# A change to a kernel

A Trainium2 kernel in Tile. Each change is traced through the code before it is run; then its result is given, and at the end why.

## The inputs

From the reference program:

~~~python
D_MODEL = 1024
BATCH = 1
SEQ = 512
DEPTH = 2
GRID_W = 64
CTX_LEN = 256
CHUNK = 64
RMS_EPS = 1e-6
MIX_W = D_MODEL
GLA_W = MIX_W // 4
GLA_HEAD_V = 64
GLA_HEADS = GLA_W // GLA_HEAD_V
GLA_HEAD_K = GLA_HEAD_V // 2
GLA_KDIM = GLA_HEADS * GLA_HEAD_K
GLA_RANK = 16
GLA_GATE_TAU = 16.0
SSD_W = MIX_W // 2
SSD_HEAD_DIM = 64
SSD_HEADS = SSD_W // SSD_HEAD_DIM
SSD_GROUPS = 2
SSD_STATE = 128
SSD_CONV_W = 5
SSD_CONV_CH = SSD_W + 2 * SSD_GROUPS * SSD_STATE
RET_W = MIX_W - GLA_W - SSD_W
RET_HEAD_DIM = 64
RET_HEADS = RET_W // RET_HEAD_DIM
ROPE_BASE = 10000.0
GLA_COLS = 2 * GLA_KDIM + 2 * GLA_W + 2 * GLA_RANK
SSD_COLS = SSD_W + SSD_CONV_CH + 2 * SSD_HEADS
RET_COLS = 4 * RET_W
IN_COLS = GLA_COLS + SSD_COLS + RET_COLS
FFN_HIDDEN = -(-8 * D_MODEL // (3 * 256)) * 256
kernel_name = "hybrid_gla_ssd_retention_dit_block"
_drawn_inputs = setup_inputs
def setup_inputs(seed: int = 0) -> dict:
    key = jax.random.key(seed)
    ks = jax.random.split(key, 24)
    f32 = jnp.float32
    nrm = lambda k, shape, s: jax.random.normal(k, shape, f32) * s
    gain = lambda k, shape: 1.0 + 0.05 * jax.random.normal(k, shape, f32)
    D = D_MODEL
    dt = jnp.exp(jax.random.uniform(ks[17], (DEPTH, 2, SSD_HEADS), f32)
                 * (math.log(0.1) - math.log(0.001)) + math.log(0.001))
    return {
        "x": nrm(ks[0], (BATCH, SEQ, D), 1.0),
        "c": nrm(ks[1], (BATCH, D), 1.0),
        "ctx": nrm(ks[2], (BATCH, CTX_LEN, D), 1.0),
        "c_ctx": nrm(ks[3], (D,), 1.0),
        "ada_w": nrm(ks[4], (DEPTH, D, 6 * D), D ** -0.5),
        "ada_b": nrm(ks[5], (DEPTH, 6 * D), 0.02),
        "norm_mix_pre": gain(ks[6], (DEPTH, D)),
        "norm_mix_post": gain(ks[7], (DEPTH, D)),
        "norm_ffn_pre": gain(ks[8], (DEPTH, D)),
        "norm_ffn_post": gain(ks[9], (DEPTH, D)),
        "w_in": nrm(ks[10], (DEPTH, D, IN_COLS), D ** -0.5),
        "w_out": nrm(ks[11], (DEPTH, MIX_W, D), MIX_W ** -0.5),
        "gla_gate_up": nrm(ks[12], (DEPTH, 2, GLA_RANK, GLA_KDIM), GLA_RANK ** -0.5),
        "gla_gate_b": nrm(ks[13], (DEPTH, 2, GLA_KDIM), 0.1),
        "gla_norm": gain(ks[14], (DEPTH, GLA_W)),
        "ssd_conv_w": nrm(ks[15], (DEPTH, SSD_CONV_W, SSD_CONV_CH), SSD_CONV_W ** -0.5),
        "ssd_conv_b": nrm(ks[16], (DEPTH, SSD_CONV_CH), 0.02),
        "ssd_dt_bias": dt + jnp.log(-jnp.expm1(-dt)),
        "ssd_a_log": jnp.log(jax.random.uniform(ks[18], (DEPTH, 2, SSD_HEADS), f32, 1.0, 16.0)),
        "ssd_d": gain(ks[19], (DEPTH, SSD_HEADS)),
        "ssd_norm": gain(ks[20], (DEPTH, SSD_W)),
        "ret_norm": gain(ks[21], (DEPTH, RET_W)),
        "ffn_w13": nrm(ks[22], (DEPTH, D, 2 * FFN_HIDDEN), D ** -0.5),
        "ffn_w2": nrm(ks[23], (DEPTH, FFN_HIDDEN, D), FFN_HIDDEN ** -0.5),
    }
def setup_inputs(seed=0):
    import zlib
    import numpy as np
    out = dict(_drawn_inputs(seed))
    spreads = {}
    factors = {'gla_gate_b': 2.769,
     'gla_norm': 3.218,
     'ssd_conv_b': 4.548,
     'ssd_d': 8.0,
     'ret_norm': 3.39}
    for name, (base, spread) in spreads.items():
        noise = np.random.default_rng([zlib.crc32(name.encode()), seed]).standard_normal(out[name].shape)
        drawn = base * np.exp(spread * noise) if base else spread * noise
        out[name] = __import__('jax').numpy.asarray(drawn.astype(out[name].dtype))
    for name, factor in factors.items():
        out[name] = (out[name] * factor).astype(out[name].dtype)
    return out
~~~

## The kernel

This version passes the check below. Parts that the changes do not touch are left out, as marked.

~~~python
from contextlib import ExitStack
import numpy as np
import concourse.bacc as bacc
import concourse.bass as bass
import concourse.tile as tile
from concourse import mybir
from concourse._compat import with_exitstack
from concourse.bass_utils import run_bass_kernel_spmd
F32 = mybir.dt.float32
F32R = mybir.dt.float32r
U8 = mybir.dt.uint8
AF = mybir.ActivationFunctionType
ALU = mybir.AluOpType
AX = mybir.AxisListType
PSUM = bass.MemoryType.PSUM
DRAM = bass.MemoryType.DRAM
D = 1024
TL, TC = 512, 256
T = TL + TC
NL = 2
FF = 2816
NF = FF // 128
EPS = 1e-6
LAT = (0, TL)
CTX = (TL, TC)
LEVELS = [64, 32, 16, 8, 4, 2, 1]
C_SSD, C_RET = 800, 2352
def _constants():
# ... lines 29 to 51 left out
    cols = np.tile(np.arange(64), TL // 64).astype(np.float32)
# ... lines 53 to 70 left out
CST, COFF, MSK = _constants()
NC0 = sum(COFF[k][1] for k in ("ident", "sel2"))
@with_exitstack
def tile_backbone(ctx: ExitStack, tc: tile.TileContext, a: dict, out: bass.AP, dbg=None):
    nc = tc.nc
    V, S, G, PE, DMA = nc.vector, nc.scalar, nc.gpsimd, nc.tensor, nc.sync
    dbg = dbg or {}
    pp = ctx.enter_context(tc.tile_pool(name="pp", bufs=1))
    wp = ctx.enter_context(tc.tile_pool(name="wp", bufs=2))
    dp = ctx.enter_context(tc.tile_pool(name="dp", bufs=1, space=DRAM))
    psm = ctx.enter_context(tc.tile_pool(name="psm", bufs=2, space=PSUM))
    psx = ctx.enter_context(tc.tile_pool(name="psx", bufs=5, space=PSUM))
    psa = ctx.enter_context(tc.tile_pool(name="psa", bufs=1, space=PSUM))
    def mm():
        return psm.tile([128, 512], F32, tag="mm", name="mm")
    def px():
        return psx.tile([128, 512], F32, tag="px", name="px")
    def pt(pool, tag, shape, dt=F32, bufs=None):
        kw = {} if bufs is None else {"bufs": bufs}
        return pool.tile(shape, dt, tag=tag, name=tag, **kw)
    def pool(name, bufs=1, side="left"):
        return tc.tile_pool(name=name, bufs=bufs, side=side, reuse_waits="tile")
    st_ = ctx.enter_context(ExitStack())
    sp = st_.enter_context(pool("start", side="right"))
    cst = pt(pp, "cst", [128, CST.shape[1]])
    crow = pt(sp, "crow", [16, 128])
# ... lines 97 to 101 left out
    def C(k, shape=None, **ax):
        o, n = COFF[k]
        v = cst[:, o:o + n]
        return v.rearrange(shape, **ax) if shape else v
# ... lines 106 to 167 left out
    def ada_chunk(ap, l, ch, nraw=2):
        kind, sub = divmod(ch, 4)
        c0 = 256 * ch
        raws = []
        for kq in range(2):
            raw = pt(ap, "araw", [128, 4, 256], bufs=nraw)
            DMA.dma_start(raw, kblk(a["ada_w"][l, 512 * kq:512 * kq + 512, c0:c0 + 256]))
            raws.append(raw)
        ps = psa.tile([128, 512], F32, tag="pa", name="pa") if ap is wp else px()
        for kq in range(2):
            for g in range(4):
                PE.matmul(ps[32 * g:32 * g + 32, 0:256], sil[:, 4 * kq + g, :], raws[kq][:, g, :],
                          start=kq == 0, stop=kq == 1)
        row = pt(ap, "arow", [128, 256], bufs=2)
        S.copy(row, ps[:, 0:256])
        if kind in (2, 5):
            w = 0 if kind == 2 else 1
            PE.matmul(ps[:2, 256:512], sel2, row, start=True, stop=True)
            ab = pt(ap, "arow", [2, 256], bufs=2)
            DMA.dma_start(ab, a["ada_b"][l:l + 1, c0:c0 + 256].to_broadcast([2, 256]))
            V.tensor_tensor(ab, ab, ps[:2, 256:512], ALU.add)
            DMA.dma_start(gts[l, w, :, 256 * sub:256 * sub + 256], ab)
            return
        k = {0: 0, 1: 1, 3: 2, 4: 3}[kind]
        for j in range(2):
            PE.matmul(ps[:, 256 + 2 * j:258 + 2 * j], row[:, 128 * j:128 * j + 128], sel2,
                      start=True, stop=True)
        ks = slice(2 * sub, 2 * sub + 2)
        dst = modc[l][:, k, :, ks]
        bias = cols[l][:, 74 + 8 * k + 2 * sub:76 + 8 * k + 2 * sub].unsqueeze(1).to_broadcast([128, 2, 2])
        V.tensor_tensor(dst, ps[:, 256:260].rearrange("p (j r) -> p r j", r=2), bias, ALU.add)
        if k in (1, 3):
            o = (0 if k == 1 else 8) + 2 * sub
            nw = cols[l][:, o:o + 2]
            V.scalar_tensor_tensor(dst, dst, 1.0, nw.unsqueeze(1).to_broadcast([128, 2, 2]), ALU.add, ALU.mult)
    def kblk(src):
        return src.rearrange("(k p) n -> p k n", p=128)
    def rstd(np_, src, n, scale, eps):
        t = pt(np_, "rs", [128, 4], bufs=6)[:, :n]
        V.tensor_scalar(t, src, scale, eps, ALU.mult, ALU.add)
        G.tensor_tensor(t, t, half[:, :n], ALU.pow)
        return t
    def mean_sq(np_, pieces):
        ss = pt(np_, "ss", [128, 2], bufs=4)
        o = 0
        sq = pt(np_, "y", [128, D])
        for i, pc in enumerate(pieces):
            n = pc.shape[1]
            S.activation(sq[:, o:o + n], pc, AF.Square, scale=1.0 / 32, accum_out=ss[:, i:i + 1])
            o += n
        t = pt(np_, "rs", [128, 4], bufs=6)[:, :1]
        if len(pieces) == 2:
            V.tensor_scalar(t, ss[:, 0:1], ss[:, 1:2], EPS, ALU.add, ALU.add)
        else:
            V.tensor_scalar_add(t, ss[:, 0:1], EPS)
        G.tensor_tensor(t, t, half[:, :1], ALU.pow)
        return t
    def pre_norm(np_, l, k, tb, x):
        r = 0 if tb < 4 else 1
        rs = mean_sq(np_, [x])
        xn = pt(np_, "xn", [128, D])
        V.tensor_scalar_mul(xn, x, rs)
        for j in range(2):
            ps = px()
            h = pt(np_, "hh", [128, 4, 128])
            for q in range(4):
                kb = 4 * j + q
                PE.transpose(ps[:, 128 * q:128 * q + 128], xn[:, 128 * kb:128 * kb + 128], ident)
            for q in range(4):
                kb = 4 * j + q
                V.tensor_scalar(h[:, q], ps[:, 128 * q:128 * q + 128],
                                modc[l][:, k + 1, r, kb:kb + 1], modc[l][:, k, r, kb:kb + 1],
                                ALU.mult, ALU.add)
            sl = (slice(None), slice(4 * j, 4 * j + 4), slice(128 * tb, 128 * tb + 128))
            S.copy(hT[0][sl], h)
            G.tensor_tensor(hT[1][sl], h, hTf[0][sl], ALU.subtract)
    def post_norm(np_, tb, pieces, xin, gw, dst):
        rs = mean_sq(np_, pieces)
        x = pt(np_, "x", [128, D], bufs=2)
        DMA.dma_start(x, xin)
        y = pt(np_, "y", [128, D])
        o = 0
        for pc in pieces:
            n = pc.shape[1]
            V.scalar_tensor_tensor(y[:, o:o + n], pc, rs, gw[:, o:o + n], ALU.mult, ALU.mult)
            o += n
        V.tensor_tensor(x, x, y, ALU.add)
        DMA.dma_start(dst, x)
        return x
    def load_gw(gp, np_, l, w, rs_):
        gw = pt(gp, "gw", [128, 2, D], bufs=1)
        wpt = pt(np_, "xn", [128, D])
        src = a["norm_mix_post"] if w == 0 else a["norm_ffn_post"]
        DMA.dma_start(wpt, src[l:l + 1, :].to_broadcast([128, D]))
        for r in rs_:
            DMA.dma_start(gw[:, r], gts[l, w, r:r + 1, :].to_broadcast([128, D]))
            G.tensor_tensor(gw[:, r], gw[:, r], wpt, ALU.mult)
        return gw
    specs = []
    state = {"next": 0, "units": {}}
    def add(name, shape, srcs, prem=None, hook=None):
        specs.append((name, shape, srcs, prem, hook))
        return len(specs) - 1
    def load(i, hp=None, tag=None):
        name, shape, srcs, prem, hook = specs[i]
        n = int(np.prod(shape[1:]))
        dims = " ".join(f"d{j}" for j in range(len(shape) - 1))
        kw = {f"d{j}": shape[j + 1] for j in range(len(shape) - 1)}
        rs = f"p ({dims}) -> p {dims}"
        hp = hp or wp
        lo = pt(hp, "wlo", [128, 2048], F32R)[:, :n].rearrange(rs, **kw)
        hi = pt(hp, "whi", [128, 2048], F32R)[:, :n].rearrange(rs, **kw)
        raw = pt(wp, "raw", [128, 2048], bufs=1)[:, :n].rearrange(rs, **kw)
        if hook:
            hook(raw)
        for dsl, src in srcs:
            DMA.dma_start(raw[dsl], src)
        if prem is not None:
            for kb in range(shape[1]):
                w = cols[prem][:, 66 + kb:67 + kb]
                S.activation(hi[:, kb], raw[:, kb], AF.Copy, scale=w)
                V.scalar_tensor_tensor(lo[:, kb], raw[:, kb], w, hi.bitcast(F32)[:, kb], ALU.mult, ALU.subtract)
        else:
            S.copy(hi, raw)
            V.tensor_tensor(lo, raw, hi.bitcast(F32), ALU.subtract)
        state["units"][i] = (hi, lo)
    def get(i, ahead=1):
        while state["next"] <= min(i + ahead, len(specs) - 1):
            j = state["next"]
            if specs[j][0] == "wo" and j > i:
                break
            load(j)
            state["next"] += 1
        return state["units"].pop(i)
    allsl = slice(None)
    def w_unit(name, src, c0, n, prem=None):
        return add(name, [128, 8, n], [((allsl,), kblk(src[:, c0:c0 + n]))], prem)
    U = [dict() for _ in range(NL)]
    GROUPS = [2, 4, 4, 4, 4, 4]
    for l in range(NL):
        wi = a["w_in"][l]
        u = U[l]
        u["small"] = add("small", [128, 8, 80],
                         [((allsl, allsl, slice(0, 32)), kblk(wi[:, 768:800])),
                          ((allsl, allsl, slice(64, 80)), kblk(wi[:, 2336:2352]))],
                         hook=lambda raw: G.memset(raw[:, :, 32:64], 0.0))
        u["xbc"] = {j: w_unit("xbc", wi, 1312 + 256 * j, 256) for j in (2, 3, 0, 1)}
        u["z"] = [w_unit("z", wi, 800 + 256 * j, 256) for j in range(2)]
        u["gqk"] = w_unit("gqk", wi, 0, 256)
        u["gv"] = w_unit("gv", wi, 256, 256)
        u["rq"] = w_unit("rq", wi, C_RET, 256)
        u["rk"] = w_unit("rk", wi, C_RET + 256, 256)
        u["rv"] = w_unit("rv", wi, C_RET + 512, 256)
        u["gr"] = w_unit("gr", wi, 512, 256)
        u["rg"] = w_unit("rg", wi, C_RET + 768, 256)
        u["wo"] = [w_unit("wo", a["w_out"][l], 256 * j, 256, l) for j in range(4)]
        u["w13"], u["w2"] = {}, {}
        w13 = a["ffn_w13"][l]
        def add13(f):
            u["w13"][f] = add("w13", [128, 8, 2, 128],
                              [((allsl, allsl, 0), kblk(w13[:, 128 * f:128 * f + 128])),
                               ((allsl, allsl, 1), kblk(w13[:, FF + 128 * f:FF + 128 * f + 128]))])
        f0, nxt = 0, 0
        for gi, gn in enumerate(GROUPS):
            top = min(f0 + gn + (1 if gi + 1 < len(GROUPS) else 0), NF)
            while nxt < top:
                add13(nxt)
                nxt += 1
            u["w2"][gi] = [add("w2", [128, gn, 512],
                               [((allsl,), kblk(a["ffn_w2"][l, 128 * f0:128 * (f0 + gn),
                                                            512 * j:512 * j + 512]))])
                           for j in range(2)]
            f0 += gn
    def gemm3(ps, lhs, rhs, n):
        hi, lo = lhs
        rh, rl = rhs
        for k in range(n):
            for p, (x, y) in enumerate(((hi, rh), (hi, rl), (lo, rh))):
                PE.matmul(ps, x(k), y(k), start=(k == 0 and p == 0), stop=(k == n - 1 and p == 2))
    def gemm_a(unit, csl, m, seg):
        t0, n = seg
        ps = mm()
        w = [(lambda k, t=t: t[:, k][:, csl]) for t in unit]
        h = [(lambda k, t=t: t[:, k, t0:t0 + n]) for t in hT]
        gemm3(ps[:m, :n], w, h, 8)
        return ps
    def gemm_b(ps, unit, tb, nk=8):
        h = [(lambda k, t=t: t[:, k, 128 * tb:128 * tb + 128]) for t in hT]
        w = [(lambda k, t=t: t[:, k]) for t in unit]
        gemm3(ps, h, w, nk)
    def bc(ap, n):
        return ap.unsqueeze(2).to_broadcast([ap.shape[0], ap.shape[1], n])
    with pool("n0") as n0:
        xa = pt(n0, "xa", [128, 6, D])
        xT = pt(n0, "xT", [128, 8, T])
        for tb in range(6):
            src = a["x"][0] if tb < 4 else a["ctx"][0]
            DMA.dma_start(xa[:, tb], src[128 * (tb % 4):128 * (tb % 4) + 128, :])
        for tb in range(6):
            x = xa[:, tb]
            rs = mean_sq(n0, [x])
            V.tensor_scalar_mul(x, x, rs)
            for j in range(2):
                ps = px()
                for q in range(4):
                    PE.transpose(ps[:, 128 * q:128 * q + 128], x[:, 512 * j + 128 * q:512 * j + 128 * q + 128],
                                 ident)
                dst = xT[:, 4 * j:4 * j + 4, 128 * tb:128 * tb + 128]
                (S.copy if j == 0 else V.tensor_copy)(dst, ps.rearrange("p (k f) -> p k f", f=128))
        for i in range(4):
            ada_chunk(n0, 0, i, 8)
            ada_chunk(n0, 0, 4 + i, 8)
            for kb in (2 * i, 2 * i + 1):
                for r, (t0, n) in enumerate((LAT, CTX)):
                    V.tensor_scalar(xT[:, kb, t0:t0 + n], xT[:, kb, t0:t0 + n], modc[0][:, 1, r, kb:kb + 1],
                                    modc[0][:, 0, r, kb:kb + 1], ALU.mult, ALU.add)
                S.copy(hT[0][:, kb], xT[:, kb])
                (G if kb % 2 else V).tensor_tensor(hT[1][:, kb], xT[:, kb], hTf[0][:, kb], ALU.subtract)
    load_params(1)
    mskf = pt(sp, "mskf", list(MSK.shape))
    DMA.dma_start(mskf, a["msk"])
    G.tensor_copy(msk, mskf)
    st_.close()
    for l in range(NL):
        last = l == NL - 1
        u = U[l]
        cl = cols[l]
        segs_all = [LAT, CTX]
        segs_out = [LAT] if last else [LAT, CTX]
        tbs_all = [4, 5, 0, 1, 2, 3]
        tbs_out = [0, 1, 2, 3] if last else tbs_all
        mx = ctx.enter_context(ExitStack())
        Ms = mx.enter_context(pool(f"Ms{l}", side="right"))
        gx = ctx.enter_context(ExitStack())
        M = gx.enter_context(pool(f"M{l}", side="right"))
        gqk = pt(M, "gqk", [128, 2, T])
        GG = pt(M, "GG", [128, 2, T])
        def proj_b(nm, tbs, evac):
            un = get(u[nm])
            for tb in tbs:
                ps = mm()
                gemm_b(ps[:, :256], un, tb)
                evac(tb, ps[:, :256])
        with pool(f"Z{l}", side="right") as Zp, pool(f"S{l}") as Sp:
            z = pt(Zp, "z", [128, 6, 512])
            CB = pt(Sp, "CB", [128, 4, T])
            xs = pt(Sp, "xs", [128, 6, 512])
            dtc = pt(Sp, "dtc", [128, 6, 16])
            gcol = pt(Sp, "gcol", [128, 6, 16])
            eG = pt(Sp, "eG", [128, 6, 16])
            decx = pt(Sp, "decx", [128, 6, 16])
            wcol = pt(Sp, "wcol", [128, 6, 16])
            with pool(f"Sa{l}") as Sa:
                un = get(u["small"])
                lr = pt(Sa, "lr", [32, T])
                dtx = pt(Sa, "dtx", [80, T])
                dte = pt(Sa, "dte", [80, T])
                R = slice(64, 80)
                gup = pt(Sa, "gup", [32, 2, 128])
                G.memset(gup, 0.0)
                for d in range(2):
                    DMA.dma_start(gup[16 * d:16 * d + 16, d], a["gla_gate_up"][l, d])
                for t0, n in segs_all:
                    ps = gemm_a(un, slice(0, 80), 80, (t0, n))
                    S.copy(lr[:, t0:t0 + n], ps[0:32, :n])
                    S.activation(dtx[R, t0:t0 + n], ps[R, :n], AF.Identity, bias=dtb[l][R, 0:1])
                    S.activation(dte[R, t0:t0 + n], ps[R, :n], AF.Abs, bias=dtb[l][R, 0:1])
                S.activation(dte[R], dte[R], AF.Exp, scale=-1.0)
                dtu = pt(Sa, "dtu", [80, T])
                V.tensor_scalar_add(dtu[R], dte[R], 1.0)
                gz = []
                for d in range(2):
                    zz = pt(Sa, f"gz{d}", [128, T])
                    ee = pt(Sa, f"ge{d}", [128, T])
                    for t0, n in segs_all:
                        ps = px()
                        PE.matmul(ps[:, :n], gup[:, d], lr[:, t0:t0 + n], start=True, stop=True)
                        S.activation(zz[:, t0:t0 + n], ps[:, :n], AF.Identity, bias=cl[:, 64 + d:65 + d])
                        S.activation(ee[:, t0:t0 + n], ps[:, :n], AF.Abs, bias=cl[:, 64 + d:65 + d])
                    S.activation(ee, ee, AF.Exp, scale=-1.0)
                    gz.append((zz, ee))
                dtl = pt(Sa, "dtl", [80, T])
                tc.keep_in_program_order(S.activation(dtl[R], dtu[R], AF.Ln))
                for d in range(2):
                    zz, ee = gz[d]
                    tc.keep_in_program_order(S.activation(ee, ee, AF.Ln, bias=1.0))
                    V.scalar_tensor_tensor(zz, zz, 0.0, ee, ALU.min, ALU.subtract)
                V.scalar_tensor_tensor(dtu[R], dtu[R], -1.0, dte[R], ALU.add, ALU.subtract)
                V.tensor_tensor(dtl[R], dtl[R], dtu[R], ALU.subtract)
                V.scalar_tensor_tensor(dtl[R], dtx[R], 0.0, dtl[R], ALU.max, ALU.add)
                V.tensor_scalar_mul(dtx[R], dtl[R], dtb[l][R, 1:2])
                for tb in range(6):
                    s_ = slice(128 * tb, 128 * tb + 128)
                    V.tensor_tensor_scan(dte[R, s_], ones[R], dtx[R, s_], 0.0, ALU.mult, ALU.add)
                    V.tensor_tensor_scan(dtu[R, s_][:, ::-1], ones[R], dtx[R, s_][:, ::-1], 0.0,
                                         ALU.mult, ALU.add)
                    V.tensor_tensor_scan(GG[:, 0, s_], ones, gz[0][0][:, s_], 0.0, ALU.mult, ALU.add)
                    V.tensor_tensor_scan(GG[:, 1, s_][:, ::-1], ones, gz[1][0][:, s_][:, ::-1], 0.0,
                                         ALU.mult, ALU.add)
                DMA.dma_start(gds[l][0:8, :], dte[64:72, :])
                DMA.dma_start(gds[l][8:16, :], dtu[72:80, :])
                pc, pg = px(), px()
                for tb in range(6):
                    s_ = slice(128 * tb, 128 * tb + 128)
                    for q, srct in enumerate((dtl, dte, dtu)):
                        o = 48 * tb + 16 * q
                        PE.transpose(pc[:, o:o + 16], srct[R, s_], ident[R, 64:80])
                rh = pt(Sa, "rh", [80, 2, 6, 16])
                idb = ident[R, 64:80].unsqueeze(1).to_broadcast([16, 6, 16])
                V.tensor_tensor(rh[R, 0], idb, dte[R].rearrange("p (b t) -> p b t", t=128)[:, :, 127:128]
                                .to_broadcast([16, 6, 16]), ALU.mult)
                V.tensor_tensor(rh[R, 1], idb, dtu[R].rearrange("p (b t) -> p b t", t=128)[:, :, 0:1]
                                .to_broadcast([16, 6, 16]), ALU.mult)
                PE.matmul(pg[:, :192], ones[R], rh[R].rearrange("p a b c -> p (a b c)"),
                          start=True, stop=True)
                pcv = pc[:, :288].rearrange("p (b q r) -> p b q r", q=3, r=16)
                pgv = pg[:, :192].rearrange("p (q b r) -> p q b r", q=2, r=16)
                V.tensor_copy(dtc, pcv[:, :, 0])
                for d in range(2):
                    r_ = slice(8 * d, 8 * d + 8)
                    V.tensor_copy(gcol[:, :, r_], pcv[:, :, 1 + d, r_])
                    V.tensor_copy(decx[:, :, r_], pgv[:, d, :, r_])
                V.tensor_tensor(wcol, decx, gcol, ALU.subtract)
                S.activation(wcol, wcol, AF.Exp)
                V.tensor_tensor(wcol, wcol, dtc, ALU.mult)
                S.activation(eG, gcol, AF.Exp)
                S.activation(decx, decx, AF.Exp)
            with pool(f"Sc{l}") as Sa:
                xpb = [pt(Sa, f"xp{j}", [128, T + 8]) for j in range(2)]
                for xp in xpb:
                    G.memset(xp[:, 0:2], 0.0)
                    G.memset(xp[:, 514:518], 0.0)
                    G.memset(xp[:, 774:776], 0.0)
                for fb in (4, 5, 6, 7, 0, 1, 2, 3):
                    if fb % 2 == 0:
                        un = get(u["xbc"][fb // 2])
                    segs = segs_out if fb >= 6 else segs_all
                    w = 772 if CTX in segs else 512
                    xp = xpb[fb % 2]
                    for t0, n in segs:
                        ps = gemm_a(un, slice(128 * (fb % 2), 128 * (fb % 2) + 128), 128, (t0, n))
                        o = 2 if t0 == 0 else 518
                        S.copy(xp[:, o:o + n], ps[:, :n])
                    acc = pt(Sa, "acc", [128, T + 4], bufs=2)
                    cw = lambda k: cl[:, 16 + 8 * k + fb:17 + 8 * k + fb]
                    V.tensor_scalar(acc[:, :w], xp[:, 0:w], cw(0), cl[:, 56 + fb:57 + fb], ALU.mult, ALU.add)
                    for k in range(1, 5):
                        V.scalar_tensor_tensor(acc[:, :w], xp[:, k:k + w], cw(k), acc[:, :w],
                                               ALU.mult, ALU.add)
                    th = pt(Sa, "th", [128, T + 4], bufs=2)
                    S.activation(th[:, :w], acc[:, :w], AF.Tanh)
                    dst = CB[:, fb - 4] if fb >= 4 else pt(Sa, "xf", [128, T], bufs=2)
                    for t0, n in segs:
                        o = 0 if t0 == 0 else 516
                        V.scalar_tensor_tensor(dst[:, t0:t0 + n], th[:, o:o + n], 1.0, acc[:, o:o + n],
                                               ALU.add, ALU.mult)
                    if fb < 4:
                        ps = [px(), px()]
                        for tb in range(6):
                            PE.transpose(ps[tb // 4][:, 128 * (tb % 4):128 * (tb % 4) + 128],
                                         dst[:, 128 * tb:128 * tb + 128], ident)
                        fs = slice(128 * fb, 128 * fb + 128)
                        S.copy(xs[:, 0:4, fs], ps[0].rearrange("p (b f) -> p b f", f=128))
                        S.copy(xs[:, 4:6, fs], ps[1][:, :256].rearrange("p (b f) -> p b f", f=128))
            for j in range(2):
                un = get(u["z"][j])
                for tb in tbs_out:
                    ps = mm()
                    gemm_b(ps[:, :256], un, tb)
                    S.copy(z[:, tb, 256 * j:256 * j + 256], ps[:, :256])
            with pool(f"Sb{l}") as Sb, tc.high_priority(offset=330):
                def ssd_state(tb, d, cur):
                    pst, pstb = px(), px()
                    for g in range(2):
                        PE.transpose(pstb[:, 128 * g:128 * g + 128], CB[:, g, 128 * tb:128 * tb + 128], ident)
                    bt = pt(Sb, "bt", [128, 256], bufs=2)
                    S.copy(bt, pstb[:, :256])
                    xw = pt(Sb, "xw", [128, 512], bufs=2)
                    G.tensor_tensor(xw.rearrange("p (h e) -> p h e", h=8),
                                    xs[:, tb].rearrange("p (h e) -> p h e", h=8),
                                    bc(wcol[:, tb, 8 * d:8 * d + 8], 64), ALU.mult)
                    for g in range(2):
                        PE.matmul(pst[:, 256 * g:256 * g + 256], bt[:, 128 * g:128 * g + 128],
                                  xw[:, 256 * g:256 * g + 256], start=True, stop=True)
                    nst = pt(Sb, "sst" if d == 0 else "sbt", [128, 512], bufs=2 if d == 0 else 4)
                    if cur is None:
                        S.copy(nst, pst)
                    else:
                        G.tensor_tensor(nst.rearrange("p (h e) -> p h e", h=8),
                                        cur.rearrange("p (h e) -> p h e", h=8),
                                        bc(decx[:, tb, 8 * d:8 * d + 8], 64), ALU.mult)
                        V.tensor_tensor(nst, nst, pst, ALU.add)
                    return nst
                def ssd_out(tb, Sf, Sbw):
                    tsl = slice(128 * tb, 128 * tb + 128)
                    cb = px()
                    for g in range(2):
                        PE.matmul(cb[:, 128 * g:128 * g + 128], CB[:, g, tsl], CB[:, 2 + g, tsl], start=True, stop=True)
                    yi = px()
                    for g in range(2):
                        Rt = pt(Sb, "Rt", [128, 2, 4, 128], bufs=2)
                        for d in range(2):
                            DMA.dma_start(Rt[:, d], gds[l][8 * d + 4 * g:8 * d + 4 * g + 4, tsl]
                                          .unsqueeze(0).to_broadcast([128, 4, 128]))
                        cbm = pt(Sb, "cbm", [128, 2, 128], bufs=2)
                        V.tensor_tensor(cbm, cb[:, 128 * g:128 * g + 128].unsqueeze(1).to_broadcast([128, 2, 128]),
                                        tri, ALU.mult)
                        W = pt(Sb, "W", [128, 4, 128], bufs=2)
                        E = pt(Sb, "E", [128, 4, 128], bufs=2)
                        for h in range(4):
                            hh = 4 * g + h
                            V.tensor_scalar(E[:, h], Rt[:, 1, h], gcol[:, tb, 8 + hh:9 + hh], None,
                                            ALU.subtract)
                            V.scalar_tensor_tensor(E[:, h], Rt[:, 0, h], gcol[:, tb, hh:hh + 1],
                                                   E[:, h], ALU.subtract, ALU.min)
                        S.activation(E, E, AF.Exp)
                        for h in range(4):
                            hh = 4 * g + h
                            V.tensor_scalar_mul(W[:, h], cbm[:, 1], dtc[:, tb, 8 + hh:9 + hh])
                            V.scalar_tensor_tensor(W[:, h], cbm[:, 0], dtc[:, tb, hh:hh + 1],
                                                   W[:, h], ALU.mult, ALU.add)
                        G.tensor_tensor(W, W, E, ALU.mult)
                        for h in range(4):
                            hh = 4 * g + h
                            PE.matmul(yi[:, 64 * hh:64 * hh + 64], W[:, h],
                                      xs[:, tb, 64 * hh:64 * hh + 64], start=True, stop=True)
                    y = pt(Sb, "y", [128, 512], bufs=2)
                    yv = y.rearrange("p (h e) -> p h e", h=8)
                    G.tensor_tensor(yv, xs[:, tb].rearrange("p (h e) -> p h e", h=8),
                                    bc(dsk[l], 64), ALU.mult)
                    V.tensor_tensor(y, y, yi, ALU.add)
                    if Sf is not None or Sbw is not None:
                        for d, st in enumerate((Sf, Sbw)):
                            if st is None:
                                continue
                            yx = px()
                            for g in range(2):
                                PE.matmul(yx[:, 256 * g:256 * g + 256], CB[:, 2 + g, tsl],
                                          st[:, 256 * g:256 * g + 256], start=True, stop=True)
                            y1 = pt(Sb, "y1", [128, 512], bufs=2)
                            V.tensor_tensor(y1.rearrange("p (h e) -> p h e", h=8),
                                            yx.rearrange("p (h e) -> p h e", h=8),
                                            bc(eG[:, tb, 8 * d:8 * d + 8], 64), ALU.mult)
                            G.tensor_tensor(y, y, y1, ALU.add)
                    tz = pt(Sb, "y1", [128, 512], bufs=2)
                    S.activation(tz, z[:, tb], AF.Tanh, scale=0.5)
                    V.scalar_tensor_tensor(tz, tz, 1.0, z[:, tb], ALU.add, ALU.mult)
                    V.tensor_tensor(z[:, tb], y, tz, ALU.mult)
                    ss = pt(Sb, "ss", [128, 1], bufs=4)
                    S.activation(tz, z[:, tb], AF.Square, accum_out=ss)
                    rs = rstd(Sb, ss, 1, 1.0 / 512, 4 * EPS)
                    V.tensor_scalar_mul(z[:, tb], z[:, tb], rs)
                    DMA.dma_start(yds[l][tsl, :], z[:, tb])
                todo = [(l, ch) for ch in range(8, 24)]
                if not last:
                    todo += [(l + 1, ch) for ch in range(8)]
                def ada_some(ad, n):
                    for _ in range(min(n, len(todo))):
                        ada_chunk(ad, *todo.pop(0))
                sf = sb = None
                for tbs in ([4, 5], [0, 1, 2, 3]):
                    need = tbs[0] in tbs_out
                    ent = {}
                    for tb in tbs[::-1]:
                        ent[tb] = sb
                        if tb != 0:
                            sb = ssd_state(tb, 1, sb)
                    for tb in tbs:
                        if need:
                            ssd_out(tb, sf, ent[tb])
                        if tb != 3:
                            sf = ssd_state(tb, 0, sf)
            un = get(u["gqk"])
            for j in range(2):
                for t0, n in (segs_out if j == 0 else segs_all):
                    ps = gemm_a(un, slice(128 * j, 128 * j + 128), 128, (t0, n))
                    if j == 0:
                        S.mul(gqk[:, j, t0:t0 + n], ps[:, :n], 32.0 ** -0.5)
                    else:
                        S.copy(gqk[:, j, t0:t0 + n], ps[:, :n])
            def to_dram(dr, c0):
                def evac(tb, ps):
                    sg = pt(Ms, "stg", [128, 256], bufs=3)
                    S.copy(sg, ps)
                    DMA.dma_start(dr[128 * tb:128 * tb + 128, c0:c0 + 256], sg)
                return evac
            proj_b("gv", tbs_all, to_dram(vds[l], 0))
            proj_b("rq", tbs_out, to_dram(qds[l], 0))
            ada_some(wp, 3)
            proj_b("rk", tbs_all, to_dram(qds[l], 256))
            ada_some(wp, 3)
            proj_b("rv", tbs_all, to_dram(vds[l], 256))
        rx = ctx.enter_context(ExitStack())
        M2 = rx.enter_context(pool(f"M2{l}"))
        vvg = pt(M2, "vvg", [128, 6, 512])
        qst = ctx.enter_context(ExitStack())
        Q = qst.enter_context(pool(f"Q{l}"))
        qk = pt(Q, "qk", [128, 6, 512])
        tok = lambda dr: dr.rearrange("(b p) n -> p b n", p=128)
        DMA.dma_start(vvg[:, :, 0:256], tok(vds[l])[:, :, 0:256])
        if last:
            DMA.dma_start(qk[:, 0:4], tok(qds[l])[:, 0:4])
            DMA.dma_start(qk[:, 4:6, 256:512], tok(qds[l])[:, 4:6, 256:512])
        else:
            DMA.dma_start(qk, tok(qds[l]))
        DMA.dma_start(vvg[:, :, 256:512], tok(vds[l])[:, :, 256:512])
        Rp = qst.enter_context(pool(f"R{l}"))
        def rope(tb):
            for j in range(2):
                v = qk[:, tb, 256 * j:256 * j + 256].rearrange("p (h a f) -> p h a f", h=4, a=2)
                t = pt(Rp, "rope", [128, 2, 4, 2, 32], bufs=1)
                for q, cs in enumerate((cosc, sinc)):
                    G.tensor_tensor(t[:, q], v, cs[:, tb].unsqueeze(1).unsqueeze(1)
                                    .to_broadcast([128, 4, 2, 32]), ALU.mult)
                V.tensor_tensor(v[:, :, 0], t[:, 0, :, 0], t[:, 1, :, 1], ALU.subtract)
                V.tensor_tensor(v[:, :, 1], t[:, 0, :, 1], t[:, 1, :, 0], ALU.add)
        def head_norm(Pl, y, dst):
            yv = y.rearrange("p (h e) -> p h e", h=4)
            sq = pt(Pl, "hsq", [128, 256], bufs=1)
            G.tensor_tensor(sq, y, y, ALU.mult)
            ss = pt(Pl, "hss", [128, 4], bufs=4)
            V.tensor_reduce(ss, sq.rearrange("p (h e) -> p h e", h=4), AX.X, ALU.add)
            rs = rstd(Pl, ss, 4, 4.0 / 64, 4 * EPS)
            V.tensor_tensor(dst.rearrange("p (h e) -> p h e", h=4), yv, bc(rs, 64), ALU.mult)
        def ret_state(tb, d, cur):
            kw = pt(Rp, "rkw", [128, 256], bufs=2)
            G.tensor_tensor(kw.rearrange("p (h e) -> p h e", h=4),
                            qk[:, tb, 256:512].rearrange("p (h e) -> p h e", h=4),
                            bc(kgf if d == 0 else kgb, 64), ALU.mult)
            ps = px()
            for pr in range(2):
                PE.matmul(ps[:, 128 * pr:128 * pr + 128], kw[:, 128 * pr:128 * pr + 128],
                          vvg[:, tb, 256 + 128 * pr:384 + 128 * pr], start=True, stop=True)
            nst = pt(Rp, f"rs{d}", [128, 2, 128], bufs=2 if d == 0 else 4)
            V.tensor_tensor(nst, ps[:, :256].rearrange("p (r f) -> p r f", r=2),
                            C("bdr").unsqueeze(1).to_broadcast([128, 2, 128]), ALU.mult)
            if cur is not None:
                for pr in range(2):
                    V.scalar_tensor_tensor(nst[:, pr], cur[:, pr], rdec[:, pr:pr + 1], nst[:, pr],
                                           ALU.mult, ALU.add)
            return nst
        def ret_out(tb, sf, sb):
# ... lines 710 to 720 left out
            A = pt(Rp, "rA", [128, 4, 128], bufs=2)
# ... lines 722 to 772 left out
        def pump(n=1):
            for _ in range(n):
                next(ret, None)
        with pool(f"G{l}") as Gp:
            sf = sb = None
            for (t0, n), tbs in ((CTX, [4, 5]), (LAT, [0, 1, 2, 3])):
# ... lines 779 to 805 left out
                if need:
                    A = pt(Gp, "A", [128, 4, TL], bufs=1)
                    for li, s in enumerate(LEVELS):
                        XX = pt(Gp, "XX", [128, 2, TL], bufs=2)[:, :, :n]
# ... lines 810 to 847 left out
                def gla_state(i, tb, d, cur):
                    ps = px()
                    PE.matmul(ps[:, :256], kwt[d][:, 128 * i:128 * i + 128], vvg[:, tb, 0:256],
                              start=True, stop=True)
                    nst = pt(Gp, f"gs{d}", [128, 256], bufs=2 if d == 0 else 4)
                    V.tensor_tensor(nst, ps[:, :256], C("bdg"), ALU.mult)
                    if cur is not None:
                        V.scalar_tensor_tensor(nst, cur, dec[d][:, i:i + 1], nst, ALU.mult, ALU.add)
                    return nst
# ... lines 857 to 888 left out
        gx.close()
        wop = rx.enter_context(pool(f"wo{l}", bufs=2, side="right"))
        qst.close()
        nps = rx.enter_context(pool(f"nw{l}", bufs=2))
        wos = []
        def load_wo():
            j = len(wos)
            load(u["wo"][j], hp=None if j < 2 else wop)
            state["next"] = u["wo"][j] + 1
            wos.append(state["units"].pop(u["wo"][j]))
# ... lines 899 to 901 left out
        def front_load(tb):
            tsl = slice(128 * tb, 128 * tb + 128)
            gt = pt(nps, "gt", [128, 512])
            ys = pt(nps, "ys", [128, 512])
            DMA.dma_start(gt, rds[l][tsl, :])
            DMA.dma_start(ys, yds[l][tsl, :])
            fr[tb] = gt, ys
# ... lines 909 to 940 left out
        def out_back(tb, po):
            tsl = slice(128 * tb, 128 * tb + 128)
            if l == 0:
                src = (a["x"][0] if tb < 4 else a["ctx"][0])[128 * (tb % 4):128 * (tb % 4) + 128, :]
            else:
                src = xsd[tsl, :]
            x = post_norm(nps, tb, po, src, gw[:, 0 if tb < 4 else 1], xsd[tsl, :])
            pre_norm(nps, l, 2, tb, x)
        prev = None
        for tb in tbs_out:
# ... lines 951 to 957 left out
        ada_some(wp, len(todo))
        with pool(f"F{l}") as F:
            acc = pt(F, "facc", [128, 6, D])
            hid = {}
            def ffn_up(f):
# ... lines 963 to 980 left out
            def ffn_down(gi, f0, gn, tb, un, j):
                ps = px()
                lh = [(lambda k, q=q: hid[f0 + k][q][:, 128 * tb:128 * tb + 128]) for q in range(2)]
                rh = [(lambda k, t=t: t[:, k]) for t in un]
                gemm3(ps, lh, rh, gn)
                ac = acc[:, tb, 512 * j:512 * j + 512]
                if gi == 0:
                    S.copy(ac, ps)
                else:
                    V.tensor_tensor(ac, ac, ps, ALU.add)
            f0, nxt = 0, 0
            for gi, gn in enumerate(GROUPS):
# ... lines 993 to 1002 left out
                else:
                    un = [get(u["w2"][gi][0], 1), get(u["w2"][gi][1], 0)]
                    with pool(f"nf{l}", 2) as nf:
                        gw = load_gw(F, nf, l, 1, [0] if last else [0, 1])
                        def ffn_back(tb):
                            tsl = slice(128 * tb, 128 * tb + 128)
                            dst = out[0, tsl, :] if last else xsd[tsl, :]
                            x = post_norm(nf, tb, [acc[:, tb]], xsd[tsl, :], gw[:, 0 if tb < 4 else 1], dst)
                            if not last:
                                pre_norm(nf, l + 1, 0, tb, x)
# ... lines 1013 to 1021 left out
NAMES = ["x", "c", "ctx", "c_ctx", "ada_w", "ada_b", "norm_mix_pre", "norm_mix_post", "norm_ffn_pre",
         "norm_ffn_post", "w_in", "w_out", "gla_gate_up", "gla_gate_b", "gla_norm", "ssd_conv_w",
         "ssd_conv_b", "ssd_dt_bias", "ssd_a_log", "ssd_d", "ssd_norm", "ret_norm", "ffn_w13", "ffn_w2"]
def kernel(**inputs):
# ... lines 1026 to 1029 left out
    aps = {k: nc.dram_tensor(f"{k}_dram", list(v.shape), mybir.dt.from_np(v.dtype),
                             kind="ExternalInput").ap() for k, v in arrays.items()}
    out = nc.dram_tensor("out_0_dram", [1, TL, D], F32, kind="ExternalOutput").ap()
    with tile.TileContext(nc, schedule_with_timeline_sim=True) as tc:
        tile_backbone(tc, aps, out)
    nc.finalize() if not nc.is_finalized() else None
# ... lines 1036 to 1038 left out
~~~

## The check

Each version is built for the chip and then run in the instruction-level simulator with its race detector on. The run must end, and the outputs must be finite and agree with the reference within bounds. A version can fail by a data race, a semaphore race, a deadlock, NaN or inf, wrong values, a read of memory that it has not written, or a refusal by the build. The simulator fills memory that was never written with NaN and refuses most reads of bytes that still belong to an earlier tile. Tile gives a tile its slot at its first write; tiles of one tag take their slots in the order in which the code first writes them, while other ready work may be reordered; a deadlock over slots is found when the kernel is built.

## Change 1, to the kernel above

~~~diff
--- before.py
+++ after.py
@@ -360,10 +360,10 @@
     with pool("n0") as n0:
         xa = pt(n0, "xa", [128, 6, D])
         xT = pt(n0, "xT", [128, 8, T])
-        for tb in range(6):
+        def x_load(tb):
             src = a["x"][0] if tb < 4 else a["ctx"][0]
             DMA.dma_start(xa[:, tb], src[128 * (tb % 4):128 * (tb % 4) + 128, :])
-        for tb in range(6):
+        def x_in(tb):
             x = xa[:, tb]
             rs = mean_sq(n0, [x])
             V.tensor_scalar_mul(x, x, rs)
@@ -374,9 +374,16 @@
                                  ident)
                 dst = xT[:, 4 * j:4 * j + 4, 128 * tb:128 * tb + 128]
                 (S.copy if j == 0 else V.tensor_copy)(dst, ps.rearrange("p (k f) -> p k f", f=128))
-        for i in range(4):
+        for i in range(3):
+            x_load(2 * i)
+            x_load(2 * i + 1)
             ada_chunk(n0, 0, i, 8)
             ada_chunk(n0, 0, 4 + i, 8)
+            x_in(2 * i)
+            x_in(2 * i + 1)
+        ada_chunk(n0, 0, 3, 8)
+        ada_chunk(n0, 0, 7, 8)
+        for i in range(4):
             for kb in (2 * i, 2 * i + 1):
                 for r, (t0, n) in enumerate((LAT, CTX)):
                     V.tensor_scalar(xT[:, kb, t0:t0 + n], xT[:, kb, t0:t0 + n], modc[0][:, 1, r, kb:kb + 1],
@@ -408,8 +415,8 @@
                 ps = mm()
                 gemm_b(ps[:, :256], un, tb)
                 evac(tb, ps[:, :256])
-        with pool(f"Z{l}", side="right") as Zp, pool(f"S{l}") as Sp:
-            z = pt(Zp, "z", [128, 6, 512])
+        with ExitStack() as sx:
+            Sp = sx.enter_context(pool(f"S{l}"))
             CB = pt(Sp, "CB", [128, 4, T])
             xs = pt(Sp, "xs", [128, 6, 512])
             dtc = pt(Sp, "dtc", [128, 6, 16])
@@ -417,6 +424,8 @@
             eG = pt(Sp, "eG", [128, 6, 16])
             decx = pt(Sp, "decx", [128, 6, 16])
             wcol = pt(Sp, "wcol", [128, 6, 16])
+            scx = sx.enter_context(ExitStack())
+            Sc = scx.enter_context(pool(f"Sc{l}"))
             with pool(f"Sa{l}") as Sa:
                 un = get(u["small"])
                 lr = pt(Sa, "lr", [32, T])
@@ -492,8 +501,8 @@
                 V.tensor_tensor(wcol, wcol, dtc, ALU.mult)
                 S.activation(eG, gcol, AF.Exp)
                 S.activation(decx, decx, AF.Exp)
-            with pool(f"Sc{l}") as Sa:
-                xpb = [pt(Sa, f"xp{j}", [128, T + 8]) for j in range(2)]
+            with scx:
+                xpb = [pt(Sc, f"xp{j}", [128, T + 8]) for j in range(2)]
                 for xp in xpb:
                     G.memset(xp[:, 0:2], 0.0)
                     G.memset(xp[:, 514:518], 0.0)
@@ -508,15 +517,15 @@
                         ps = gemm_a(un, slice(128 * (fb % 2), 128 * (fb % 2) + 128), 128, (t0, n))
                         o = 2 if t0 == 0 else 518
                         S.copy(xp[:, o:o + n], ps[:, :n])
-                    acc = pt(Sa, "acc", [128, T + 4], bufs=2)
+                    acc = pt(Sc, "acc", [128, T + 4], bufs=2)
                     cw = lambda k: cl[:, 16 + 8 * k + fb:17 + 8 * k + fb]
                     V.tensor_scalar(acc[:, :w], xp[:, 0:w], cw(0), cl[:, 56 + fb:57 + fb], ALU.mult, ALU.add)
                     for k in range(1, 5):
                         V.scalar_tensor_tensor(acc[:, :w], xp[:, k:k + w], cw(k), acc[:, :w],
                                                ALU.mult, ALU.add)
-                    th = pt(Sa, "th", [128, T + 4], bufs=2)
+                    th = pt(Sc, "th", [128, T + 4], bufs=2)
                     S.activation(th[:, :w], acc[:, :w], AF.Tanh)
-                    dst = CB[:, fb - 4] if fb >= 4 else pt(Sa, "xf", [128, T], bufs=2)
+                    dst = CB[:, fb - 4] if fb >= 4 else pt(Sc, "xf", [128, T], bufs=2)
                     for t0, n in segs:
                         o = 0 if t0 == 0 else 516
                         V.scalar_tensor_tensor(dst[:, t0:t0 + n], th[:, o:o + n], 1.0, acc[:, o:o + n],
@@ -529,6 +538,8 @@
                         fs = slice(128 * fb, 128 * fb + 128)
                         S.copy(xs[:, 0:4, fs], ps[0].rearrange("p (b f) -> p b f", f=128))
                         S.copy(xs[:, 4:6, fs], ps[1][:, :256].rearrange("p (b f) -> p b f", f=128))
+            Zp = sx.enter_context(pool(f"Z{l}", side="right"))
+            z = pt(Zp, "z", [128, 6, 512])
             for j in range(2):
                 un = get(u["z"][j])
                 for tb in tbs_out:
~~~

### Trace

1. The diff, hunk by hunk.
 - Hunk 1: the load loop and the norm loop of `n0` become functions `x_load(tb)` and `x_in(tb)` (`xa`, `xT`, tags `y`, `ss`, `rs`, PSUM tag `px`).
 - Hunk 2: three trips of two loads, two `ada_chunk` calls and two `x_in` calls; then chunks 3 and 7; then the modulation loop over i = 0..3 (`modc[0]`, `hT`, tags `araw`, `arow`, `px`).
 - Hunk 3: the combined `with` for `Z{l}` and `S{l}` becomes an ExitStack `sx` that opens only `S{l}`; `z` is no longer made here.
 - Hunk 4: `Sc{l}` opens in `scx` before `Sa{l}`.
 - Hunks 5 to 7: `with scx:`; tags `xp0`, `xp1`, `acc`, `th`, `xf` come from `Sc` instead of the rebound `Sa`.
 - Hunk 8: `Z{l}` (right side) and `z` appear after the convolution.

2. Coverage of hunk 1 and 2. Trip i=0 loads tb 0,1, runs chunks 0 and 4, then norms tb 0,1. Trip i=1: tb 2,3 and chunks 1, 5. Trip i=2: tb 4,5 and chunks 2, 6. The tail runs chunks 3 and 7. So all six blocks and chunks 0..7 run once. In `x_load`, `src` is `x` for tb<4 and `ctx` for 4 and 5, as before, with `tb % 4` giving rows 0 and 128 of ctx.

3. Is every `modc` column written before the modulation reads it? Chunk ch has `kind, sub = divmod(ch, 4)`: 0..3 write k=0, 4..7 write k=1, at `ks = slice(2 * sub, 2 * sub + 2)`. After chunks 3 and 7 columns 0..7 of both rows exist. The read for kb=6,7 uses the columns of sub=3. The modulation also reads all 768 tokens of `xT[:, kb]`; tb=5 ends at column 767 and its `x_in` is issued in trip 2, before the modulation loop. `sil`, `sel2` and `cols[0]` are set up in lines left out, but those precede the `n0` block in both versions, and the earlier chunk calls still come after them.

4. Could slot rotation in `n0` lock up? `araw` has 8 slots and each chunk takes 2. The order is chunks 0,4,1,5,2,6,3,7, so the fifth chunk (2) reuses the raws of chunk 0, freed by that chunk's eight matmuls. Those need only `sil` and two earlier DMAs. On the sync queue `x_load(4)` and `x_load(5)` stand ahead of the loads of chunk 2, so no load that chunk 0 needs lies behind the waiting one. `arow` has 2 slots: one row per chunk here, since kind is 0 or 1; the third waits for two tiny matmuls of the first. `y` uses one slot: it is written by `mean_sq` only, released after its Square. No cycle arises.

5. PSUM in the same block. `ada_chunk` with `ap` equal to `n0` takes one `px` tile, closed by the reads in `V.tensor_tensor(dst, ps[:, 256:260]...)`. `x_in` takes two more, each read by `S.copy` or `V.tensor_copy`. Five slots rotate, and no tile is held across another's allocation. In a chunk, the four column strips write columns 0..255 with `start` at kq=0: each strip is its own quadrant, so one strip's start does not clear another's bits. The later matmuls into columns 256 and up start after `row` has been copied from finished sums, so cleared bits cost nothing. The inside of the function is untouched.

6. Do the ExitStacks nest legally? `scx = sx.enter_context(ExitStack())`, then `Sc` is entered in it, then `with pool(f"Sa{l}")` opens and closes on top. `with scx:` returns the same stack and closes `Sc` at its end; when `sx` ends, `scx` exits a second time with no callbacks left. Left side order is S, Sc, Sa, close Sa, close Sc, open Sb, close Sb, close S. Right side order is Ms, M, Z; `sx` leaves Z before S. Both sides are last-in first-out. `gx`, holding M, closes much later.

7. Is it a problem that the tiles of `Sc` are asked for after `Sa` was opened above it? The code has the same shape elsewhere with its own tiles: `stg` in `Ms` is first asked for while M and Z stand above it, and `gw` goes into F after `nf` opens. Pool sizes are therefore not fixed at the moment the next pool opens, and this use matches that.

8. Space per partition. `Sa`: nine [*, T] tiles (lr, dtx, dte, dtu, gz0, ge0, gz1, ge1, dtl) of 3072 bytes give 27648; gup 1024, rh 768: 29440. `Sc`: xp 2×3104, acc 2×3088, th 2×3088, xf 2×3072: 24704. Together 54144, now with no Z live. Before, Z 12288 plus Sa 29440 was 41728, so this phase grows by 12416. The later phase is Z 12288 plus Sb: bt 2048, xw 4096, sst 4096, sbt 8192, Rt 8192, cbm 2048, W 4096, E 4096, y 4096, y1 4096, sum 45056, plus small tiles: more than 57344. That phase stands on the same S, Ms, M and persistent pools and already fits. The new phase stays at least 3200 bytes below it, so no new peak appears.

9. `z`: who writes and reads it? The first write is `S.copy(z[:, tb, 256 * j:256 * j + 256], ps[:, :256])` in the loop right after its creation; all readers sit in `ssd_out` later. For the last layer only tb 0..3 are written, and `need` is false for [4, 5], so blocks 4 and 5 are not read. No line between the old and new place names `z`.

10. Can the right-side Z share bytes with the freed Sa or Sc and race? Z is opened after both are closed, and its pool carries `reuse_waits="tile"`, so a first write into overlapping bytes depends on the releases of the old tiles. The same holds for Sb over Sc and Sa. Those old tiles are read by convolution and dt work that needs nothing from Z or Sb. `tc.high_priority(offset=330)` alters priority, not dependences.

11. With Sc apart from Sa, convolution work may overlap the dt work. Do the shared resources tangle? Weight order stays small, xbc, z, as `get` is called in the same sequence. `mm` tiles are first written in code order, `pc, pg` keep their place ahead of the convolution's `px` tiles, and their writers depend on dt work only. The two ordered `Ln` groups read `dtu` and `ee`, which depend on no convolution output. The `xp` memsets cover 0:2, 514:518, 774:776, and the reads of 772 columns with shift 4 end at 776; for the 512-wide case they end at 516. Complete.

12. Weighing. No operand changes engine, dtype or shape; the changes are order and pool lifetime. The riskiest new access is the first write of `z` into right-side space that Sa or Sc may have held; the tile-level reuse waits close it. The second risk is the added footprint of Sa beside Sc, which the sum in step 8 places under the Sb phase. The forecast is that the version passes.

Verdict before the run: it passes the check (chance of passing: 91 in 100).

### Result

The version passed the check.

## Why change 1 passed

A near version read memory that it had not written, or went out of bounds:

~~~text
RuntimeError: Attempt to read data for sbuf tensor xT_135 (id: 20) accessed memory that's partially uninitialized
~~~

From that version to this one:

~~~diff
--- before.py
+++ after.py
@@ -375,11 +375,14 @@
                 dst = xT[:, 4 * j:4 * j + 4, 128 * tb:128 * tb + 128]
                 (S.copy if j == 0 else V.tensor_copy)(dst, ps.rearrange("p (k f) -> p k f", f=128))
-        for tb in range(6):
-            x_load(tb)
-        for i in range(4):
-            for tb in ((0, 1, 2), (3, 4, 5), (), ())[i]:
-                x_in(tb)
+        for i in range(3):
+            x_load(2 * i)
+            x_load(2 * i + 1)
             ada_chunk(n0, 0, i, 8)
             ada_chunk(n0, 0, 4 + i, 8)
+            x_in(2 * i)
+            x_in(2 * i + 1)
+        ada_chunk(n0, 0, 3, 8)
+        ada_chunk(n0, 0, 7, 8)
+        for i in range(4):
             for kb in (2 * i, 2 * i + 1):
                 for r, (t0, n) in enumerate((LAT, CTX)):
~~~

The easiest place to break was the modulation loop. Each trip handles two `kb` blocks, but over all tokens: `for r, (t0, n) in enumerate((LAT, CTX))` reads `xT[:, kb, t0:t0 + n]` for 0..511 and 512..767. Each `x_in(tb)` writes only 128 of those columns, for every `kb`.

The near version ran `x_in` by `((0, 1, 2), (3, 4, 5), (), ())[i]` inside the modulation loop. At i = 0 only columns 0..383 of `xT` had been written when `kb` 0 and 1 were modulated. The LAT read is likely the one that stopped the run: its columns 384..511 were still empty. The message names `xT_135` as "partially uninitialized", which fits.

In this version `for i in range(3)` finishes all six `x_in` calls, chunks 3 and 7 follow, and only then does the `for i in range(4)` loop modulate. The rule comes from the code and the message: Tile orders a read after writes already traced, so a write that stands later in the code cannot supply it. Chunks 0..7 likewise fill the k=0 and k=1 entries of `modc[0]` before the modulation loop reads them.

For the pool changes, `z` is made before its first writer, and `reuse_waits="tile"` governs reused space.

The trace in hindsight. The forecast was right. Step 3 decided it: the modulation reads all 768 columns of `xT[:, kb]`, and the last `x_in` precedes it. Step 1 miscounts the diff, which has seven hunks: the tag changes are hunks 5 and 6, and `Z{l}` with `z` reappears in hunk 7. Nothing in the forecast rests on that numbering. The recounts hold: 29440 bytes for `Sa`, 24704 for `Sc`, 54144 together, against 57344 for `Z` plus the listed `Sb` tiles, a margin of 3200.

Step 3 rests partly on left-out lines for `sil`, `sel2` and `cols[0]`. Step 12 ranked the reuse of space by `z` as the riskiest access, while the near version's run broke on `xT`, which step 3 had already closed. The pass settles, for the build and simulator, the late tile requests from `Sc` in step 7, the space in step 8 and the absence of a slot cycle in step 4. On a chip it was not run.

To carry over. When load, transpose and scaling loops are regrouped, compare the axis each loop advances on: a step that reads every token of one feature block must stand after the writers of all token blocks.
